# A change to a kernel

A Trainium2 kernel in raw Bass. Each change is traced through the code before it is run; then its result is given, and at the end why.

## The inputs

From the reference program:

~~~python
D_MODEL = 1024
BATCH = 1
SEQ = 256
DEPTH = 1
DEC_BATCH = 1
DEC_SEQ = 4096
PAST_LEN = 512
GRID_W = 64
D_MIX = 1024
W_GRP = 256
HEAD_DIM = 64
N_HEADS_A = W_GRP // HEAD_DIM
WIN_H = 8
WIN_W = 16
CONV_W = 3
N_FOURIER = 4
N_HEADS_D = 4
DK = 64
DV = 64
GATE_RANK = 16
GLA_TAU = 16.0
CHUNK = 64
RMS_EPS = 1e-6
N_IN = 14 * W_GRP + 2 * GATE_RANK
kernel_name = 'hybrid_dit_na_conv_fnet_gla_step'
_drawn_inputs = setup_inputs
def setup_inputs(seed: int = 0) -> dict:
    key = jax.random.key(seed)
    ks = jax.random.split(key, 24)
    nrm = lambda kk, shape, s: jax.random.normal(kk, shape, jnp.float32) * s
    return {
        'x_prompt': nrm(ks[0], (BATCH, SEQ, D_MODEL), 1.0),
        'x_sample': nrm(ks[1], (DEC_BATCH, DEC_SEQ, D_MODEL), 1.0),
        'cache_k': nrm(ks[2], (DEC_BATCH, DEPTH, N_HEADS_A, PAST_LEN, HEAD_DIM), 1.0),
        'cache_v': nrm(ks[3], (DEC_BATCH, DEPTH, N_HEADS_A, PAST_LEN, HEAD_DIM), 1.0),
        'state_gla': nrm(ks[4], (DEC_BATCH, DEPTH, 2, N_HEADS_D, DK, DV), 0.5),
        'c': nrm(ks[5], (DEC_BATCH, D_MODEL), 1.0),
        'c_ctx': nrm(ks[6], (D_MODEL,), 1.0),
        'norm_g': 1.0 + nrm(ks[7], (DEPTH, D_MODEL), 0.02),
        'w_mod': nrm(ks[8], (DEPTH, D_MODEL, 3 * D_MODEL), 0.5 * D_MODEL ** -0.5),
        'b_mod': nrm(ks[9], (DEPTH, 3 * D_MODEL), 0.02),
        'w_in': nrm(ks[10], (DEPTH, D_MODEL, N_IN), D_MODEL ** -0.5),
        'q_norm_g': 1.0 + nrm(ks[11], (DEPTH, HEAD_DIM), 0.02),
        'k_norm_g': 1.0 + nrm(ks[12], (DEPTH, HEAD_DIM), 0.02),
        'rpb': nrm(ks[13], (DEPTH, N_HEADS_A, 2 * WIN_H - 1, 2 * WIN_W - 1), 0.1),
        'conv_w': nrm(ks[14], (DEPTH, CONV_W, W_GRP), CONV_W ** -0.5),
        'gla_up_f': nrm(ks[15], (DEPTH, GATE_RANK, W_GRP), GATE_RANK ** -0.5),
        'gla_bias_f': nrm(ks[16], (DEPTH, W_GRP), 0.1),
        'gla_up_b': nrm(ks[17], (DEPTH, GATE_RANK, W_GRP), GATE_RANK ** -0.5),
        'gla_bias_b': nrm(ks[18], (DEPTH, W_GRP), 0.1),
        'gla_norm_g': 1.0 + nrm(ks[19], (DEPTH, DV), 0.02),
        'w_out': nrm(ks[20], (DEPTH, D_MIX, D_MODEL), D_MIX ** -0.5),
    }
def setup_inputs(seed=0):
    import zlib
    import numpy as np
    out = dict(_drawn_inputs(seed))
    spreads = {}
    factors = {'cache_k': 8.0,
     'cache_v': 8.0,
     'state_gla': 8.0,
     'q_norm_g': 8.0,
     'k_norm_g': 3.13,
     'rpb': 8.0,
     'gla_norm_g': 8.0}
    for name, (base, spread) in spreads.items():
        noise = np.random.default_rng([zlib.crc32(name.encode()), seed]).standard_normal(out[name].shape)
        drawn = base * np.exp(spread * noise) if base else spread * noise
        out[name] = __import__('jax').numpy.asarray(drawn.astype(out[name].dtype))
    for name, factor in factors.items():
        out[name] = (out[name] * factor).astype(out[name].dtype)
    return out
~~~

## The kernel

This version passes the check below. Parts that the changes do not touch are left out, as marked.

~~~python
from contextlib import ExitStack, contextmanager
import numpy as np
import concourse.bass as bass
from concourse import mybir
F32 = mybir.dt.float32
F32R = mybir.dt.float32r
ACT = mybir.ActivationFunctionType
ALU = mybir.AluOpType
AX = mybir.AxisListType
P = 128
DM = 1024
K8 = DM // P
# ... lines 13 to 18 left out
W_GRP = 256
HD = 64
# ... lines 21 to 23 left out
RANK = 16
TAU = 16.0
EPS = 1e-6
N_IN = 14 * W_GRP + 2 * RANK
# ... lines 28 to 33 left out
QB_R, QB_C, WIN_KR, WIN_KC = 8, 16, 15, 32
COL_BASE = (0, 8, 24, 32)
# ... lines 36 to 44 left out
        def sem(name):
            sems.append(nc.alloc_semaphore(name=name))
            return sems[-1]
# ... lines 48 to 72 left out
def modulation_stage(nc, io, keep, begun):
    with stage(nc) as (ctx, new_sem):
        sb = lambda name, shape, dt=F32: ctx.enter_context(nc.sbuf_tensor("m_" + name, shape, dt))
        sem = lambda name: new_sem("m_" + name)
        SLOTS = 4
        BLOCKS = 3 * DM // 512
        SCALE = (2, 3)
        tile_rows = lambda n: slice(32 * (n % 4), 32 * (n % 4) + 2)
        craw = sb("craw", [2, DM])
        cact = sb("cact", [2, DM])
        c_t = sb("c_t", [P, K8, 2])
# ... lines 84 to 90 left out
        ps_c = ctx.enter_context(nc.psum_tensor("m_psc", [P, K8, 2], F32))
        ps_m = [ctx.enter_context(nc.psum_tensor(f"m_ps{n}", [P, 512], F32)) for n in range(BLOCKS)]
# ... lines 93 to 101 left out
        def _(sp):
# ... lines 103 to 105 left out
            for k in range(K8):
# ... lines 107 to 112 left out
            for n, (k, nk, c0, wd, _, _) in enumerate(weight_pieces(PASS_BLOCKS[0])[:4]):
                sp.dma_start(begun["w_raw"][n][:, 0:nk * wd].rearrange("p (k n) -> p k n", k=nk),
                             io["w_in"][0, k * P:(k + nk) * P, c0:c0 + wd].rearrange("(k p) n -> p k n", p=P)).then_inc(begun_in, 16)
# ... lines 116 to 121 left out
        def _(pool):
# ... lines 123 to 130 left out
            for e, c in enumerate((0, 1, 3)):
                for q in range(QB_C):
                    col = c * QB_C + q
                    first = min(max(col - WIN_W // 2, 0), GRID_W - WIN_W)
                    at = first - COL_BASE[c]
                    pool.tensor_copy(btab[:, e, q, at:at + WIN_W], rel[:, first - col + WIN_W - 1:first - col + 2 * WIN_W - 1]).then_inc(btab_set, 1)
# ... lines 137 to 151 left out
        def _(pe):
            pe.wait_ge(idn, 2)
            pe.wait_ge(silu_c, 1)
            for k in range(K8):
# ... lines 156 to 158 left out
            for k in range(K8):
                pe.wait_ge(w_in[k % SLOTS], 16 * (k // SLOTS + 1))
                for n in range(BLOCKS):
                    last = pe.matmul(ps_m[n][tile_rows(n), :], c_t[:, k, :], wm[k % SLOTS][:, n * 512:(n + 1) * 512],
                                     start=(k == 0), stop=(k == K8 - 1))
# ... lines 164 to 166 left out
            for v in range(2):
                for k in range(K8):
                    n = 2 * v + k // 4
                    a = 32 * (n % 4)
                    last = pe.transpose(ps_m[n][:, (k % 4) * 2:(k % 4) * 2 + 2], m[a:a + 2, n, (k % 4) * P:(k % 4) * P + P], keep["ident"][a:a + 2, a:a + 2])
            last.then_inc(columns_mm, 1)
        @block.vector
        def _(dve):
# ... lines 175 to 177 left out
            dve.wait_ge(chunk_mm, K8)
            for n in (*SCALE, 0, 1, 4, 5):
                a = tile_rows(n)
                dve.tensor_tensor(m[a, n, :], ps_m[n][a, :], bm[a, n, :], ALU.add).then_inc(rows_sb, 1)
            for i, n in enumerate(SCALE):
                a = tile_rows(n)
                dve.wait_ge(rows_sb, i + 1)
                dve.tensor_scalar(m[a, n, :], m[a, n, :], 1.0, DM ** 0.5, ALU.add, ALU.mult).then_inc(scaled, 1)
# ... lines 186 to 190 left out
            for n in range(4):
                dve.tensor_copy(keep["mod"][:, n // 2, n % 2 * 4:n % 2 * 4 + 4, :], ps_m[n][:, 0:8].rearrange("p (k j) -> p k j", j=2)).then_inc(columns_sb, 1)
            dve.wait_ge(columns_sb, 4)
def product(pe, out, left_hi, left_lo, right_hi, right_lo, ready=None):
    for k in range(K8):
# ... lines 196 to 199 left out
        last = pe.matmul(out, left_lo(k), right_hi(k), start=False, stop=(k == K8 - 1))
    return last
def weight_pieces(blocks):
    out, at, group = [], 0, 0
    for c0, n in blocks:
        for c in range(0, n, 512):
            wd = min(512, n - c)
            nk = min(K8, 2 * 512 // wd)
            out += [(k, nk, c0 + c, wd, at + c, group) for k in range(0, K8, nk)]
            group += 1
        at += n
# ... lines 211 to 220 left out
PASS_BLOCKS = [[(QA, 1024), (AF, 2 * RANK), (QD, 1024)], [(UC, 512), (BB, 1024)]]
def projection_stage(nc, io, keep, which, begun=None, early=None):
    blocks = PASS_BLOCKS[which]
    pieces = weight_pieces(blocks)
    width = sum(n for _, n in blocks)
    G = pieces[-1][5] + 1
    G_QK, G_V, G_A, G_QKD, G_VD = range(5)
    starts = [min(p[4] for p in pieces if p[5] == g) for g in range(G)] + [width]
    with stage(nc) as (ctx, new_sem):
        pre = f"p{which}_"
        sb = lambda name, shape, dt=F32: ctx.enter_context(nc.sbuf_tensor(pre + name, shape, dt))
# ... lines 232 to 254 stand in the diff
             "hi_done", "lo_done", "mm"))
        w_in = [sem(f"w_in{s}") for s in range(4)]
        xr_in = [sem(f"xr_in{s}") for s in range(2)]
        xt_in = [sem(f"xt_in{s}") for s in range(2)]
        bank_free = [sem(f"bank_free{g}") for g in range(G)]
        rows_sent = [sem(f"rows_sent{s}") for s in range(2)]
        t_sent = [sem(f"t_sent{s}") for s in range(2)]
        if which == 0:
            rows = begun["rows"]
            w_raw = begun["w_raw"]
            gqk = sb("gqk", [P, 2 * NH * HD])
            qkt, qkl = (sb(n, [P, 4, P], F32R) for n in ("qkt", "qkl"))
# ... lines 267 to 274 stand in the diff
            grow, decay = (sb(n, [P, 2, W_GRP]) for n in ("grow", "decay"))
            squares = la[:, :, :].rearrange("p d c -> p (d c)")
            dq = sb("dq", [P, 2, W_GRP])
            dq_rows = sb("dq_rows", [P, 2 * W_GRP])
            turned = w_raw[1][:, :].rearrange("p (a c) -> p a c", c=W_GRP)
            qd, ki = turned[:, 0::3, :], turned[:, 1:3, :]
            ke = w_raw[0][:, 0:512].rearrange("p (d c) -> p d c", d=2)
            ke_rows = w_raw[0][:, 512:1024]
            ps_g = ps("ps_g", [P, 4, P])
            (aug_done, z_mm, abs_done, neg_done, ez_done, lz_done, la_done, cum_done, exps, dq_mm, dq_sb, qd_done, ki_done, ke_done,
             ke_mm, ke_sb, dec_done, gla_sent, rest_set, rest_done) = (sem(n) for n in (
# ... lines 286 to 291 stand in the diff
            w_raw = [sb(f"w_raw{s}", [P, 1024]) for s in range(4)]
            rows = [sb(f"rows{s}", [P, 3, W_GRP]) for s in range(2)]
            zero = sb("zero", [1, W_GRP])
            silu_g = sb("silu_g", [P, W_GRP])
# ... lines 296 to 300 left out
            ps_u = ps("ps_u", [P, 2, P])
            ps_g = ps("ps_g", [P, 2, 2, P])
            table = sb("table", [P, 2, P])
            y_sb = [sb(f"y_sb{s}", [P, 2, W_GRP]) for s in range(2)]
            ps_y = [ps(f"ps_y{z}", [P, W_GRP]) for z in range(2)]
# ... lines 306 to 317 left out
        def mm_at(t, n):
            return t * G + n + 1 + 2 * G
# ... lines 320 to 322 left out
        def send_direction(eng, t, d):
            apart, at = ((512, 1024), (520, 512))[d]
            to = io["scan"][d, bass.ds(t, 1)].rearrange("a k n -> (a k) n")
            for h in range(2):
                half = slice(h * HD, h * HD + HD)
                eng.dma_start(to[:, 0:2 * apart].rearrange("k (x n) -> k x n", x=2)[:, :, h * 2 * P:(h + 1) * 2 * P],
                              turned[half, 2 * d:2 * d + 2, :]).then_inc(gla_sent, 16)
                eng.dma_start(to[:, at + 4 * h:at + 4 * h + 4], dec[half, d, :]).then_inc(gla_sent, 16)
# ... lines 331 to 334 left out
        def _(sp):
            def load_rows(t, s, j):
                sp.dma_start(xr[s][:, :], token_rows(io, "x_columns" if which else "x_sample", "x_prompt", t, j)).then_inc(xr_in[s], 16)
            def load_turned(t, s, j):
                src = io["x_prompt_t"][t - N_GRID // P:t - N_GRID // P + 1] if j else io["x_columns_t" if which else "x_sample_t"][bass.ds(t, 1)]
# ... lines 340 to 343 left out
            for n, (k, nk, c0, wd, a0, _) in enumerate(pieces):
# ... lines 345 to 349 left out
                if n >= 4:
                    sp.wait_ge(w_lo_done, n - 3)
                sp.dma_start(w_raw[n % 4][:, 0:nk * wd].rearrange("p (k n) -> p k n", k=nk),
                             io["w_in"][0, k * P:(k + nk) * P, c0:c0 + wd].rearrange("(k p) n -> p k n", p=P)).then_inc(w_in[n % 4], 16)
# ... lines 354 to 369 left out
            def load_early():
                b = ROWS // QB_R - 1
                queries = slice(b * QB_R * GRID_W, (b + 1) * QB_R * GRID_W)
                keys = slice(row_base(b) * GRID_W, (row_base(b) + WIN_KR) * GRID_W)
                for to, name, p, at in (("q_hi", "qk_hi", 0, queries), ("q_lo", "qk_lo", 0, queries), ("k_hi", "qk_hi", 2, keys), ("k_lo", "qk_lo", 2, keys)):
                    sp.dma_start(early[to][:, :, :].bitcast(F32), io[name][p:p + 2, :, at].rearrange("p k t -> k p t")).then_inc(early_in, 16)
            for t, s, j in token_tiles(sp, FIRST, 4):
# ... lines 377 to 379 left out
                if which == 0:
                    ahead(sp, (t - 1) * P * (2 * W_GRP * 4), (t - 1) * (HD * SCAN_W * 4), tok * (2 * W_GRP * 4))
                if which == 1:
# ... lines 383 to 390 left out
                if which == 0:
# ... lines 392 to 423 left out
            if which == 0:
# ... lines 425 to 441 left out
        def _(pool):
            pool.memset(half_pow[:, :], -0.5).then_inc(consts, 1)
            pool.memset(eps[:, 0:1], DM * EPS).then_inc(consts, 1)
            pool.memset(eps[:, 1:9], HD * EPS).then_inc(consts, 1)
            pool.memset(ones[:, :], 1.0).then_inc(consts, 1)
            pool.wait_ge(consts, 4)
            if which == 1:
                pool.memset(zero[:, :], 0.0).then_inc(consts, 1)
                pool.wait_ge(consts, 5)
# ... lines 451 to 467 stand in the diff
                pool.wait_ge(ve_done, t + 1)
                pool.tensor_tensor(rstd[s][:, :], ve[s][:, :], half_pow[:, 0:1], ALU.pow).then_inc(rstd_done, 1)
                pool.wait_ge(rstd_done, t + 1)
# ... lines 471 to 482 left out
            def rests(t):
# ... lines 484 to 486 left out
                for d, end in ((0, HD - 1), (1, 0)):
                    chunks = lambda a: a[:, d, :].rearrange("k (n t) -> k n t", t=HD)
                    pool.tensor_tensor(chunks(ke), chunks(cum)[:, :, end:end + 1].broadcast_to([P, 4, HD]), chunks(cum), ALU.subtract).then_inc(rest_set, 1)
            for t in range(2):
                prepare(t, t)
            for t, s, j in token_tiles(pool, FIRST, 2):
                if which == 0 and not (isinstance(t, int) and t == 0):
# ... lines 494 to 496 left out
                if which == 0:
                    pool.wait_ge(qk_ss, t + 2)
                    pool.tensor_tensor(qve[:, :], qss[:, :], eps[:, 1:9], ALU.add).then_inc(qk_ve, 1)
# ... lines 500 to 502 left out
                    pool.wait_ge(neg_done, t + 1)
                    pool.tensor_tensor(la[:, :, :], la[:, :, :], cum[:, :, :], ALU.subtract).then_inc(la_done, 1)
                    rests(t)
            if which == 0:
                keys(LAST)
        @block.scalar
        def _(act):
            if which == 0:
# ... lines 511 to 516 left out
            for g in range(G):
                act.sem_inc(bank_free[g], 1)
            if which == 0:
# ... lines 520 to 527 left out
                act.activation(xr[s][:, :], xr[s][:, :], ACT.Square, accum_out=ss[s][:, :]).then_inc(sq_done, 1)
            def high(t, s):
                act.wait_ge(mm, t * G + G)
                act.wait_ge(shifted, t + 1)
# ... lines 532 to 538 stand in the diff
                act.activation(cum[:, :, :], cum[:, :, :], ACT.Ln, bias=1.0).then_inc(lz_done, 1)
            def decays(t):
                act.wait_ge(cum_done, t + 1)
                if not isinstance(t, int) or t:
# ... lines 543 to 545 left out
                act.activation(decay[:, :, :], cum[:, :, :], ACT.Exp, scale=-1.0 / TAU)
                act.activation(grow[:, :, :], cum[:, :, :], ACT.Exp, scale=1.0 / TAU).then_inc(exps, 1)
                act.wait_ge(exps, t + 1)
                for d, end, order in ((0, HD - 1, 1), (1, 0, -1)):
                    last = act.activation(dec[:, d, :].rearrange("k (a n) -> k a n", a=2), grow[:, d, :].rearrange("k (a n t) -> k a n t", a=2, t=HD)[:, :, ::order, end], ACT.Copy)
# ... lines 551 to 553 left out
            def keep_keys(t):
# ... lines 555 to 557 left out
                act.activation(ke_rows, ps_g[:, :, :].rearrange("p a b -> p (a b)"), ACT.Copy).then_inc(ke_sb, 1)
            square(0, 0)
            for n, (k, nk, c0, wd, a0, _) in enumerate(pieces):
                if n == 3:
                    high(0, 0)
# ... lines 563 to 570 stand in the diff
                    square(t + 2, s)
                done, stored = (t - s) * 8 + 16, (t - s) * 24 + 16
                if which == 0:
                    act.wait_ge(mm, mm_at(t, G_QK))
                    act.wait_ge(qk_ss, t + 1)
                    act.activation(squares[:, :], ps_m[G_QK][:, :], ACT.Square).then_inc(qk_sq, 1)
                    act.wait_ge(rows_sent[s], stored)
                    act.wait_ge(mm, mm_at(t, G_V))
                    act.activation(rows[s][:, R_V:R_G], ps_m[G_V][:, 0:W_GRP], ACT.Copy)
# ... lines 580 to 586 left out
                    act.activation(qkt[:, :, :], ps_q[:, :, :], ACT.Copy).then_inc(qkt_sb, 1)
                    act.activation(rows[s][:, R_G:R_GD], ps_m[G_V][:, W_GRP:512], ACT.Silu).then_inc(bank_free[G_V], 1)
                    act.wait_ge(mm, mm_at(t, G_VD))
                    act.activation(rows[s][:, R_VD:R_W], ps_m[G_VD][:, 0:W_GRP], ACT.Copy)
                    act.activation(rows[s][:, R_GD:R_VD], ps_m[G_VD][:, W_GRP:512], ACT.Silu).then_inc(bank_free[G_VD], 1)
# ... lines 592 to 596 left out
                    act.activation(dq[:, :, :].rearrange("k a c -> k (a c)"), ps_g[:, :, :].rearrange("p a b -> p (a b)"), ACT.Copy).then_inc(dq_sb, 1)
                    decays(t)
                else:
                    stored = (t - s) * 16 + 16
                    act.wait_ge(mm, mm_at(t, 0))
                    act.activation(u_tok[:, :], ps_m[0][:, 0:W_GRP], ACT.Copy).then_inc(u_done, 1)
                    act.wait_ge(rows_sent[s], stored)
                    act.activation(rows[s][:, 2, :], ps_m[0][:, W_GRP:512], ACT.Silu).then_inc(bank_free[0], 1)
                    if more(t, 1):
                        high(t + 1, 1 - s)
                    if not (isinstance(t, int) and (t == 0 or t > GRID_T)):
# ... lines 608 to 610 left out
                        for z in range(2):
                            last = act.activation(y_sb[1 - s][:, z, :], ps_y[z][:, :], ACT.Copy)
                        last.then_inc(y_done, 1)
                    act.wait_ge(mm, mm_at(t, 2))
                    act.activation(h_b[:, :], ps_m[2][:, 0:W_GRP], ACT.Copy)
                    act.activation(silu_g[:, :], ps_m[2][:, W_GRP:512], ACT.Silu).then_inc(bank_free[2], 1)
# ... lines 617 to 619 left out
                    act.activation(g_sb[s][:, :, :].rearrange("t r (f c) -> t f r c", f=2), ps_g[:, :, :, :], ACT.Copy).then_inc(dft_sb, 1)
            if which == 0:
# ... lines 622 to 629 left out
        def _(pe):
            pe.sem_inc(mm, 2 * G)
            def spread_norm(t, s):
# ... lines 633 to 638 stand in the diff
                pe.wait_ge(dq_sb, t + 1)
                for b in range(4):
                    last = pe.transpose(ps_g[:, b, :], ke[:, b // 2, (b % 2) * P:(b % 2) * P + P], keep["ident"][:, :])
                last.then_inc(ke_mm, 1)
            def first_step(t, s):
# ... lines 644 to 646 left out
                for r in range(2):
                    for z in range(2):
                        half = slice(64 * z, 64 * z + 64)
                        last = pe.matmul(ps_y[z][:, :], table[half, r, :], g_sb[s][half, r, :], start=(r == 0), stop=(r == 1))
                last.then_inc(y_mm, 1)
            spread_norm(0, 0)
# ... lines 653 to 659 stand in the diff
                def group(g):
                    a, b = starts[g], starts[g + 1]
                    def split_yet(k):
                        for n, (k0, _, _, _, _, of) in enumerate(pieces):
                            if of == g and k0 == k:
                                pe.wait_ge(w_lo_done, n + 1)
                    if not first or b - a < P:
                        pe.wait_ge(w_lo_done, sum(1 for p in pieces if p[5] <= g))
                    if which == 0 and g == G_A:
                        if not first:
                            pe.wait_ge(abs_done, t)
                            pe.wait_ge(neg_done, t)
# ... lines 672 to 682 stand in the diff
                    product(pe, ps_m[g][:, 0:b - a], lambda k: h_hi[s][:, k, :], lambda k: h_lo[s][:, k, :],
                            lambda k: w_hi[:, k, a:b], lambda k: w_lo[:, k, a:b], split_yet if first else None).then_inc(mm, 1)
                group(0)
# ... lines 686 to 688 left out
                if which == 0:
                    if not first:
                        turn_keys(t - 1)
                    group(G_A)
# ... lines 693 to 695 left out
                    pe.wait_ge(qk_ready, t + 1)
                    pe.wait_ge(qkl_sb, t + 1)
                    for b in range(4):
# ... lines 699 to 706 stand in the diff
                    pe.wait_ge(bank_free[G_QKD], t + 2)
                    if not first:
                        pe.wait_ge(ke_sb, t)
# ... lines 710 to 728 left out
            if which == 0:
                turn_keys(LAST)
        @block.vector
        def _(dve):
# ... lines 733 to 740 left out
            if which == 0:
# ... lines 742 to 745 left out
            def norm(t, s, j):
                dve.wait_ge(xt_in[s], (t - s) * 8 + 16)
                dve.wait_ge(spread, t + 1)
                dve.tensor_tensor(xt[s][:, :, :], xt[s][:, :, :], ps_r[:, s, :].unsqueeze(1).broadcast_to([P, K8, P]), ALU.mult).then_inc(normed, 1)
                dve.wait_ge(normed, t + 1)
                for k in range(K8):
                    last = dve.tensor_scalar(xt[s][:, k, :], xt[s][:, k, :], keep["mod"][:, 1, k, j:j + 1], keep["mod"][:, 0, k, j:j + 1],
                                             ALU.mult, ALU.add)
                last.then_inc(shifted, 1)
            def low(t, s):
                dve.wait_ge(hi_done, t + 1)
                dve.tensor_tensor(h_lo[s][:, :, :], xt[s][:, :, :], h_hi[s][:, :, :], ALU.subtract).then_inc(lo_done, 1)
# ... lines 758 to 764 left out
            norm(0, 0, 0)
            for n, (k, nk, c0, wd, a0, _) in enumerate(pieces):
                if n == 1:
# ... lines 768 to 775 stand in the diff
                                  ALU.mult).then_inc(gqk_set, 1)
                dve.wait_ge(gqk_set, 1)
                for h in range(1, NH):
# ... lines 779 to 785 stand in the diff
                        queries(t - 1)
                    heads = lambda a: a.rearrange("t (h d) -> t h d", h=8)
                    dve.wait_ge(qk_sq, t + 1)
                    dve.tensor_reduce(qss[:, :], heads(squares[:, :]), AX.X, ALU.add).then_inc(qk_ss, 1)
# ... lines 790 to 794 left out
                    dve.tensor_tensor(heads(qk), heads(ps_m[G_QK][:, :]), qr[:, :].unsqueeze(2).broadcast_to([P, 8, HD]),
                                      ALU.mult).then_inc(bank_free[G_QK], 1)
                    dve.wait_ge(bank_free[G_QK], t + 2)
                    dve.tensor_tensor(qk, qk, gqk[:, :], ALU.mult).then_inc(qk_ready, 1)
# ... lines 799 to 809 stand in the diff
                    dve.tensor_tensor_scan(cum[:, 0, :], reset[:, :], la[:, 0, :], 0.0, ALU.mult, ALU.add)
                    dve.tensor_tensor_scan(cum[:, 1, ::-1], reset[:, :], la[:, 1, ::-1], 0.0, ALU.mult, ALU.add).then_inc(cum_done, 1)
                    dve.wait_ge(qkt_sb, t + 2)
                    dve.wait_ge(t_sent[1], t * 16 + 16)
                    dve.tensor_tensor(qkl[:, :, :], ps_q[:, :, :], qkt[:, :, :], ALU.subtract).then_inc(qkl_sb, 1)
                else:
# ... lines 816 to 822 left out
                    dve.tensor_tensor(rows[s][:, 1, :], ps_m[1][:, 0:W_GRP], silu_g[:, :], ALU.mult)
                    dve.tensor_tensor(rows[s][:, 0, :], ps_m[1][:, W_GRP:512], h_b[:, :], ALU.mult).then_inc(bank_free[1], 1)
            if which == 0:
# ... lines 826 to 841 left out
def attention_scan_stage(nc, io, keep, early, fourier):
    PT = N_PROMPT // P
    CC = PAST // P
    C = P // 2
# ... lines 846 to 849 left out
    BLOCKS = ROWS // QB_R
# ... lines 851 to 853 left out
    with stage(nc) as (ctx, new_sem):
        sb = lambda name, shape, dt=F32: ctx.enter_context(nc.sbuf_tensor("a_" + name, shape, dt))
        sem = lambda name: new_sem("a_" + name)
        two = lambda name, shape, dt=F32: [sb(f"{name}{s}", shape, dt) for s in range(2)]
# ... lines 858 to 889 left out
        here = lambda d: slice(d * HD, d * HD + HD)
        head_rows = lambda h: slice(h % 2 * HD, h % 2 * HD + HD)
        other = lambda d: slice((1 - d) * HD, (1 - d) * HD + HD)
# ... lines 893 to 925 left out
        def _(sp):
# ... lines 927 to 948 left out
            def load_scan(i, s):
                for d in DIRS:
                    at = 0 if d == 0 else 512
                    sp.dma_start(scan[s][here(d), at:at + 1032],
# ... lines 953 to 955 left out
            def load_bias(e, b):
                for q in range(QB_R):
                    r = b * QB_R + q
                    first = min(max(r - WIN_H // 2, 0), ROWS - WIN_H)
                    at = (first - row_base(b)) * WIN_KC
                    sp.dma_start(bias[q * QB_C:(q + 1) * QB_C, e, :, at:at + WIN_H * WIN_KC],
# ... lines 962 to 1096 left out
        def _(act):
# ... lines 1098 to 1104 left out
            act.activation(ck_hi[:, :, :], ck_f[:, :, :], ACT.Copy).then_inc(ck_hi_done, 1)
# ... lines 1106 to 1120 left out
            def scale_out(tile, h):
# ... lines 1122 to 1127 left out
                act.activation(o_sb[s][:, h * HD:(h + 1) * HD], ps_o[:, s * W_GRP + h * HD:s * W_GRP + (h + 1) * HD], ACT.Copy,
                               scale=r_total[:, h % 2:h % 2 + 1]).then_inc(o_done, 1)
            def copy_scan(i, s):
# ... lines 1131 to 1133 left out
                act.activation(od_sb[s][:, :, :].rearrange("t d n -> t (d n)"), ps_g[:, :], ACT.Copy).then_inc(od_done, 1)
# ... lines 1135 to 1138 left out
            for tile in query_tiles(act):
                i, jb, b, c, kb = tile
                for h in range(NH):
                    v = 4 * i + h
                    if b is not None:
                        act.wait_ge(t_done, 2 * v + 2)
                        act.activation(p_t[h % 2][:, WIN_P:], ps_t[1][:, :], ACT.Copy).then_inc(t1_sb, 1)
# ... lines 1146 to 1156 left out
        def _(pe):
# ... lines 1158 to 1200 left out
            def values(tile, h):
# ... lines 1202 to 1205 left out
                head = slice(h * HD, h * HD + HD)
# ... lines 1207 to 1215 left out
                at = s * W_GRP + h * HD
                for n, (m, val) in enumerate(todo):
# ... lines 1218 to 1224 left out
                    for z in range(2):
                        last = pe.matmul(ps_o[z * HD:z * HD + HD, at:at + HD], p_t[p][:, m * P + z * HD:m * P + z * HD + HD], val,
                                         start=(n == 0), stop=(n == len(todo) - 1))
                last.then_inc(pv_done, 1)
            def scan_scores(i, s):
                for a in range(NH):
                    for c in range(2):
                        at = slice(a * P + c * C, a * P + c * C + C)
                        for d in DIRS:
                            last = pe.matmul(ps_g[other(d), at], inv_k[s][here(d), at], turned[s][d][here(d), at], start=True, stop=True)
# ... lines 1235 to 1277 left out
        def _(dve):
            dve.sem_inc(t0_sb, 1)
            dve.wait_ge(ck_hi_done, 1)
            dve.tensor_tensor(ck_lo[:, :, :], ck_f[:, :, :], ck_hi[:, :, :], ALU.subtract).then_inc(ck_lo_done, 1)
            def maxima(tile, h):
# ... lines 1283 to 1292 left out
                dve.tensor_tensor_reduce(out=s_sb[p][:, 0:N_WIN], in0=ps_w[p][:, 0:N_WIN], in1=bias[:, e, h, :], scale=1.0, scalar=NEG,
                                         op0=ALU.add, op1=ALU.max, accum_out=max_w[:, p:p + 1]).then_inc(w_done, 1)
# ... lines 1295 to 1303 left out
            def first_update(i):
# ... lines 1305 to 1308 left out
                dve.tensor_tensor(s_mid[:, :], s_dec[:, :], ps_g[:, 0:W_GRP], ALU.add).then_inc(mid_done, 1)
            def second_update(i):
# ... lines 1311 to 1313 left out
                else:
                    dve.tensor_tensor(s_at[:, :], s_dec[:, :], ps_g[:, W_GRP:2 * W_GRP], ALU.add).then_inc(new_done, 1)
# ... lines 1316 to 1320 left out
            for tile in query_tiles(dve):
                i, jb, b, c, kb = tile
                for h in range(NH):
                    p, v = h % 2, 4 * i + h
                    dve.wait_ge(exp_done, v + 1)
                    if b is not None:
                        dve.tensor_tensor(total[:, p:p + 1], sums[:, p, 0:1], sums[:, p, 1:2], ALU.add).then_inc(sum_done, 1)
# ... lines 1328 to 1343 left out
def fourier_stage(nc, io, keep, early):
    GROUPS = 8
    BANKS = 6
    SLOTS = 4
    with stage(nc) as (ctx, new_sem):
        sb = lambda name, shape, dt=F32: ctx.enter_context(nc.sbuf_tensor("f_" + name, shape, dt))
        sem = lambda name: new_sem("f_" + name)
# ... lines 1351 to 1356 left out
        ps = [ctx.enter_context(nc.psum_tensor(f"f_ps{b}", [P, 2, W_GRP], F32)) for b in range(BANKS)]
# ... lines 1358 to 1366 left out
        def evict(copy, n):
            return copy(yx[n // 2 % SLOTS][:, n % 2 * 2:n % 2 * 2 + 2, :], ps[n % BANKS][:, :, :])
        @block.sync
        def _(sp):
            for i in range(GROUPS // 2, GROUPS):
                at = 8 * i - 32
                sp.dma_start(mid[1][:, at:at + 8, :], io["y1"][i].rearrange("r b q c -> (r b) q c")).then_inc(group_in[i], 16)
# ... lines 1374 to 1400 left out
        def _(act):
# ... lines 1402 to 1412 left out
            act.activation(yp[:, :, :], ps_p[:, :, :], ACT.Copy).then_inc(yp_sb, 1)
# ... lines 1414 to 1423 left out
def output_stage(nc, io, keep):
    PIECES = [(h, m) for h in range(2) for m in range(K8 // 2)]
    LOADS = 9
    with stage(nc) as (ctx, new_sem):
        sb = lambda name, shape, dt=F32: ctx.enter_context(nc.sbuf_tensor("o_" + name, shape, dt))
        sem = lambda name: new_sem("o_" + name)
        two = lambda name, shape, dt=F32: [sb(f"{name}{s}", shape, dt) for s in range(2)]
# ... lines 1431 to 1463 left out
        w_hi_done, w_lo_done, small_in, taps_in, gn_in, gn_done, pow_set = (
            sem(n) for n in ("w_hi_done", "w_lo_done", "small_in", "taps_in", "gn_in", "gn_done", "pow_set"))
# ... lines 1466 to 1470 left out
        mm, gated, added = sem("mm"), sem("gated"), sem("added")
# ... lines 1472 to 1474 left out
        def _(sp):
# ... lines 1476 to 1486 left out
            def load_weights(which):
                for n in which:
                    h, m = PIECES[n]
                    if n >= 4:
                        sp.wait_ge(w_lo_done, n - 3)
# ... lines 1492 to 1509 left out
        def _(pool):
# ... lines 1511 to 1516 left out
            def join(t, s):
# ... lines 1518 to 1525 left out
                pool.tensor_tensor(ve[:, :], ss[:, :], eps[:, :], ALU.add).then_inc(ve_done, 1)
# ... lines 1527 to 1539 left out
        def _(act):
# ... lines 1541 to 1547 left out
            act.activation(gn8[:, :], gn[:, :], ACT.Copy, scale=8.0).then_inc(gn_done, 1)
# ... lines 1549 to 1552 left out
            def high(t, s, _):
                act.wait_ge(mm, t * 2 + 2)
                for b in range(2):
                    act.wait_ge(turned, t * 2 + b + 5)
                    act.activation(y_hi[s][:, 4 * b:4 * b + 4, :], ps_t[b][:, :, :], ACT.Copy).then_inc(hi_done, 1)
            def split_high(which):
                for n in which:
                    h, m = PIECES[n]
                    act.wait_ge(w_in[n % 4], 16 * (n // 4 + 1))
                    act.activation(w_hi[:, 2 * m:2 * m + 2, 512 * h:512 * h + 512], stage_w[n % 4][:, :, :], ACT.Copy).then_inc(w_hi_done, 1)
# ... lines 1563 to 1577 left out
        def _(pe):
            pe.sem_inc(mm, 4)
# ... lines 1580 to 1589 left out
            for t, s, j in tile_pairs(pe):
                pe.wait_ge(lo_done, t * 2 + 4)
                for h in range(2):
                    pe.wait_ge(gated, t * 2 + h + 1)
                    pe.wait_ge(w_lo_done, (h + 1) * len(PIECES) // 2)
                    cols = slice(h * 512, h * 512 + 512)
                    product(pe, ps_y[s][h][:, :], lambda k: y_hi[s][:, k, :], lambda k: y_lo[s][:, k, :],
                            lambda k: w_hi[:, k, cols], lambda k: w_lo[:, k, cols]).then_inc(mm, 1)
# ... lines 1598 to 1600 left out
        def _(dve):
# ... lines 1602 to 1607 left out
            def combine(t, s):
# ... lines 1609 to 1612 left out
                dve.tensor_tensor(o[:, :], od[s][:, 0, :], od[s][:, 1, :], ALU.add).then_inc(o_sum, 1)
# ... lines 1614 to 1616 left out
                dve.tensor_reduce(ss[:, :], heads(o_sq[:, :]), AX.X, ALU.add).then_inc(ss_done, 1)
                dve.wait_ge(mixed, t + 1)
                dve.wait_ge(uw_done, t + 1)
                dve.tensor_reduce(conv[:, :], u_w[:, :, :].rearrange("p a c -> p c a"), AX.X, ALU.add).then_inc(conv_done, 1)
# ... lines 1621 to 1623 left out
            def low(t, s, _):
                for b in range(2):
                    dve.wait_ge(hi_done, t * 2 + b + 1)
                    dve.tensor_tensor(y_lo[s][:, 4 * b:4 * b + 4, :], ps_t[b][:, :, :], y_hi[s][:, 4 * b:4 * b + 4, :],
                                      ALU.subtract).then_inc(lo_done, 1)
            def split_low(which):
                for n in which:
                    h, m = PIECES[n]
                    part = slice(2 * m, 2 * m + 2), slice(512 * h, 512 * h + 512)
                    dve.wait_ge(w_hi_done, n + 1)
                    dve.tensor_tensor(w_lo[:, part[0], part[1]], stage_w[n % 4][:, :, :], w_hi[:, part[0], part[1]],
                                      ALU.subtract).then_inc(w_lo_done, 1)
# ... lines 1636 to 1643 left out
            for t, s, j in tile_pairs(dve):
                prepare_next(low, t, s)
                dve.wait_ge(x_in[s], (t - s) * 8 + 16)
                for h in range(2):
# ... lines 1648 to 1650 left out
                    dve.wait_ge(mm, t * 2 + h + 5)
# ... lines 1652 to 1655 left out
                    dve.tensor_tensor(y[s][:, cols], gx[s][:, cols], x[s][:, cols], ALU.add).then_inc(added, 1)
def build(nc, io):
    with ExitStack() as ctx:
        sb = lambda name, shape: ctx.enter_context(nc.sbuf_tensor(name, shape, F32))
# ... lines 1660 to 1667 left out
        with ExitStack() as inner:
            first = lambda name, cols: inner.enter_context(nc.sbuf_tensor(name, [P, 2, cols], F32R))
# ... lines 1670 to 1672 left out
            fourier = {"second": inner.enter_context(nc.sbuf_tensor("f_second", [P, 64, 64], F32)),
                       "mid": inner.enter_context(nc.sbuf_tensor("f_mid0", [P, 32, W_GRP], F32))}
# ... lines 1675 to 1706 left out
    arrays, io = {}, {}
# ... lines 1708 to 1721 left out
        io[name] = nc.dram_tensor("out_" + name, shape, F32, kind="ExternalOutput").ap()
    for name, shape in SCRATCH:
        io[name] = nc.dram_tensor("s_" + name, shape, F32, kind="Internal").ap()
# ... lines 1725 to 1727 left out
~~~

## The check

Each version is built for the chip and then run in the instruction-level simulator with its race detector on. The run must end, and the outputs must be finite and agree with the reference within bounds. A version can fail by a data race, a semaphore race, a deadlock, NaN or inf, wrong values, a read of memory that it has not written, or a refusal by the build. The simulator fills memory that was never written with NaN and refuses most reads of bytes that still belong to an earlier tile. The race detector takes semaphore waits and drains, with what follows from them, as order. Queue order serves between TensorE's matmuls and transposes, except in the row-tile case below; on another engine it does not order a compute instruction's write after an earlier compute instruction's read, whatever the distance. It also counts as data races, when nothing orders them, two engines on one PSUM bank and 32-partition quadrant, reads included; two matmuls from different row tiles of one tiling mode into one bank and quadrant; and two Pool instructions in which different Q7 cores both read or both write the same 16 partitions, the cores being counted from each operand's start partition. A wait on an engine's compute instruction covers its earlier compute instructions. Most reads of SBUF or PSUM bytes last written under another tensor's name are refused, padding included.

## Change 1, to the kernel above

~~~diff
--- before.py
+++ after.py
@@ -232,23 +232,34 @@
         ps = lambda name, shape: ctx.enter_context(nc.psum_tensor(pre + name, shape, F32))
         sem = lambda name: new_sem(pre + name)
         if which == 0:
-            w_a = sb("w_a", [P, K8, 4 * RANK], F32R)
+            w_a = sb("w_a", [P, K8, P], F32R)
+            rank_rows = w_a[:, :, :].rearrange("p k (d c) -> p k d c", d=2)
         kept = width - 2 * RANK if which == 0 else width
         w_hi = sb("w_hi", [P, K8, kept], F32R)
         w_lo = sb("w_lo", [P, K8, kept], F32R)
         def halves(k, nk, wd, a0):
             if wd == 2 * RANK:
-                return w_a[:, k:k + nk, 0:wd], w_a[:, k:k + nk, wd:2 * wd]
+                return rank_rows[:, :, :, 0:RANK], rank_rows[:, :, :, RANK:2 * RANK]
             at = a0 - 2 * RANK if kept < width and a0 >= 1024 else a0
             return w_hi[:, k:k + nk, at:at + wd], w_lo[:, k:k + nk, at:at + wd]
+        def loaded(n, nk, wd):
+            raw = w_raw[n % 4][:, 0:nk * wd]
+            if wd == 2 * RANK:
+                return raw.rearrange("p (k d r) -> p k d r", k=nk, d=2)
+            return raw.rearrange("p (k n) -> p k n", k=nk)
         xr = begun["xr"] if begun else [sb(f"xr{s}", [P, DM]) for s in range(2)]
         xt = begun["xt"] if begun else [sb(f"xt{s}", [P, K8, P]) for s in range(2)]
-        h_hi = [sb(f"h_hi{s}", [P, K8, P], F32R) for s in range(2)]
-        h_lo = [sb(f"h_lo{s}", [P, K8, P], F32R) for s in range(2)]
+        h_both = [sb(f"h_both{s}", [P, 2, K8, P], F32R) for s in range(2)]
+        h_hi, h_lo = ([h[:, part, :, :] for h in h_both] for part in range(2))
         ones = sb("ones", [P, P])
         diag = [sb(f"diag{s}", [P, P]) for s in range(2)]
-        ps_r = ps("ps_r", [P, 2, P])
-        ps_m = [ps(f"ps_m{g}", [P, 512]) for g in range(G)]
+        if which == 0:
+            ps_zr = ps("ps_zr", [P, 2, 512])
+            ps_a, ps_z = ps_zr[:, 0, 0:2 * P], ps_zr[:, :, 2 * P:]
+            ps_r = ps_zr[:, 1, 0:2 * P].rearrange("p (s t) -> p s t", s=2)
+        else:
+            ps_r = ps("ps_r", [P, 2, P])
+        ps_m = [None if which == 0 and g == G_A else ps(f"ps_m{g}", [P, 512]) for g in range(G)]
         (w_hi_done, w_lo_done, small_in, consts, sq_done, ve_done, rstd_done, diag_done, spread, normed, shifted, hi_done,
          lo_done, mm) = (sem(n) for n in (
              "w_hi_done", "w_lo_done", "small_in", "consts", "sq_done", "ve_done", "rstd_done", "diag_done", "spread", "normed", "shifted",
@@ -267,8 +278,10 @@
             ps_q = ps("ps_q", [P, 4, P])
             qk_sq, qk_ss, qk_ve, qk_r, qk_ready, qkt_mm, qkt_sb, qkl_sb, gqk_set, cache_out = (
                 sem(n) for n in ("qk_sq", "qk_ss", "qk_ve", "qk_r", "qk_ready", "qkt_mm", "qkt_sb", "qkl_sb", "gqk_set", "cache_out"))
-            up = sb("up", [4 * RANK + 1, 2, W_GRP])
-            aug = sb("aug", [4 * RANK + 1, P])
+            up = sb("up", [P, 2, P])
+            aug = sb("aug", [P, P])
+            aug_low = sb("aug_low", [P, P])
+            one_row = sb("one_row", [P, 1])
             reset = sb("reset", [P, W_GRP])
             la = sb("la", [P, 2, W_GRP])
             cum = sb("cum", [P, 2, W_GRP])
@@ -286,6 +299,7 @@
                  "aug_done", "z_mm", "abs_done", "neg_done", "ez_done", "lz_done", "la_done", "cum_done", "exps", "dq_mm", "dq_sb",
                  "qd_done", "ki_done", "ke_done", "ke_mm", "ke_sb", "dec_done", "gla_sent", "rest_set", "rest_done"))
             up_in = sem("up_in")
+            w_a_clear, aug_part = sem("w_a_clear"), sem("aug_part")
             dec = sb("dec", [P, 2, 4])
             qss, qve, qr = (sb(n, [P, 8]) for n in ("qss", "qve", "qr"))
         else:
@@ -451,17 +465,21 @@
                 for row in (0, N_GRID + 1, N_TOK + 2):
                     pool.dma_start(io["conv_u"][row:row + 1, :], zero[:, :]).then_inc(zero_out, 16)
             else:
+                pool.memset(w_a[:, :, :].bitcast(F32), 0.0).then_inc(w_a_clear, 1)
                 pool.memset(up[:, :, :], 0.0).then_inc(consts, 1)
                 pool.memset(reset[:, :], 1.0).then_inc(consts, 1)
-                pool.wait_ge(consts, 6)
-                pool.memset(aug[4 * RANK:4 * RANK + 1, :], 1.0).then_inc(consts, 1)
+                pool.memset(one_row[:, :], 0.0).then_inc(consts, 1)
                 pool.wait_ge(consts, 7)
+                for d in range(2):
+                    pool.memset(one_row[d * HD + 2 * RANK:d * HD + 2 * RANK + 1, :], 1.0).then_inc(consts, 1)
+                    pool.wait_ge(consts, 8 + d)
                 pool.memset(reset[:, :].rearrange("p (c t) -> p c t", t=HD)[:, :, 0:1], 0.0).then_inc(consts, 1)
                 for d, (w, b) in enumerate((("gla_up_f", "gla_bias_f"), ("gla_up_b", "gla_bias_b"))):
                     for part in range(2):
-                        at = (2 * part + d) * RANK
-                        pool.dma_start(up[at:at + RANK, d, :], io[w].rearrange("a r n -> (a r) n")).then_inc(up_in, 16)
-                    pool.dma_start(up[4 * RANK:4 * RANK + 1, d, :], io[b]).then_inc(up_in, 16)
+                        at = d * HD + part * RANK
+                        pool.dma_start(up[at:at + RANK, :, :], io[w].rearrange("a r (b n) -> (a r) b n", b=2)).then_inc(up_in, 16)
+                    at = d * HD + 2 * RANK
+                    pool.dma_start(up[at:at + 1, :, :], io[b].rearrange("a (b n) -> a b n", b=2)).then_inc(up_in, 16)
             def prepare(t, s):
                 pool.wait_ge(sq_done, t + 1)
                 pool.tensor_tensor(ve[s][:, :], ss[s][:, :], eps[:, 0:1], ALU.add).then_inc(ve_done, 1)
@@ -532,7 +550,7 @@
                 act.activation(h_hi[s][:, :, :], xt[s][:, :, :], ACT.Copy).then_inc(hi_done, 1)
             def log_decays(t):
                 act.wait_ge(z_mm, t + 1)
-                act.activation(cum[:, :, :].rearrange("k d c -> k (d c)"), ps_m[G_A][:, :], ACT.Abs).then_inc(abs_done, 1)
+                act.activation(cum[:, :, :], ps_z, ACT.Abs).then_inc(abs_done, 1)
                 act.wait_ge(abs_done, t + 1)
                 act.activation(cum[:, :, :], cum[:, :, :], ACT.Exp, scale=-1.0).then_inc(ez_done, 1)
                 act.wait_ge(ez_done, t + 1)
@@ -563,8 +581,9 @@
                 if n == 4:
                     square(1, 1)
                 act.wait_ge(w_in[n % 4], 16 * (n // 4 + 1))
-                act.activation(halves(k, nk, wd, a0)[0], w_raw[n % 4][:, 0:nk * wd].rearrange("p (k n) -> p k n", k=nk),
-                               ACT.Copy).then_inc(w_hi_done, 1)
+                if wd == 2 * RANK:
+                    act.wait_ge(w_a_clear, 1)
+                act.activation(halves(k, nk, wd, a0)[0], loaded(n, nk, wd), ACT.Copy).then_inc(w_hi_done, 1)
             act.wait_ge(w_lo_done, len(pieces))
             for t, s, j in token_tiles(act, FIRST, 2):
                 if more(t, 2):
@@ -633,6 +652,9 @@
                 pe.wait_ge(diag_done, t + 1)
                 if not isinstance(t, int) or t > 1:
                     pe.wait_ge(normed, t - 1)
+                    if which == 0:
+                        pe.wait_ge(abs_done, t - 1)
+                        pe.wait_ge(neg_done, t - 1)
                 pe.matmul(ps_r[:, s, :], ones[:, :], diag[s][:, :], start=True, stop=True).then_inc(spread, 1)
             def turn_keys(t):
                 pe.wait_ge(ke_done, 2 * t + 2)
@@ -653,7 +675,7 @@
             pe.wait_ge(small_in, 32 if which == 0 else 48)
             if which == 0:
                 pe.wait_ge(up_in, 96)
-                pe.wait_ge(consts, 8)
+                pe.wait_ge(consts, 10)
             for t, s, j in token_tiles(pe, FIRST, 2):
                 pe.wait_ge(lo_done, t + 1)
                 first = isinstance(t, int) and t == 0
@@ -672,11 +694,9 @@
                     else:
                         pe.wait_ge(bank_free[g], t + 1)
                     if b - a < P:
-                        for k in range(K8 - 1):
-                            pe.matmul(ps_m[g][0:4 * RANK, 0:P], w_a[:, k, :], h_hi[s][:, k, :], start=(k == 0), stop=False)
                         for k in range(K8):
-                            pe.matmul(ps_m[g][0:2 * RANK, 0:P], w_a[:, k, 0:2 * RANK], h_lo[s][:, k, :], start=False, stop=False)
-                        pe.matmul(ps_m[g][0:4 * RANK, 0:P], w_a[:, K8 - 1, :], h_hi[s][:, K8 - 1, :], start=False, stop=True).then_inc(mm, 1)
+                            last = pe.matmul(ps_a, w_a[:, k, :], h_both[s][:, :, k, :], start=(k == 0), stop=(k == K8 - 1))
+                        last.then_inc(mm, 1)
                         return
                     if kept < width and g > G_A:
                         a, b = a - 2 * RANK, b - 2 * RANK
@@ -699,8 +719,10 @@
                         last = pe.transpose(ps_q[:, b, :], rows[s][:, b * P:(b + 1) * P], keep["ident"][:, :])
                     last.then_inc(qkt_mm, 1)
                     pe.wait_ge(aug_done, t + 1)
-                    for b in range(4):
-                        last = pe.matmul(ps_m[G_A][:, b * P:(b + 1) * P], up[:, b // 2, (b % 2) * P:(b % 2) * P + P], aug[:, :], start=True, stop=True)
+                    for b in range(2):
+                        for d in range(2):
+                            rows_d = slice(d * HD, d * HD + HD)
+                            last = pe.matmul(ps_z[:, d, b * P:(b + 1) * P], up[rows_d, b, :], aug[rows_d, :], start=True, stop=True)
                     last.then_inc(z_mm, 1)
                     if not first:
                         group(G_VD)
@@ -768,8 +790,7 @@
                     low(0, 0)
                 dve.wait_ge(w_hi_done, n + 1)
                 high_part, low_part = halves(k, nk, wd, a0)
-                dve.tensor_tensor(low_part, w_raw[n % 4][:, 0:nk * wd].rearrange("p (k n) -> p k n", k=nk),
-                                  high_part, ALU.subtract).then_inc(w_lo_done, 1)
+                dve.tensor_tensor(low_part, loaded(n, nk, wd), high_part, ALU.subtract).then_inc(w_lo_done, 1)
             if which == 0:
                 dve.wait_ge(small_in, 32)
                 dve.tensor_scalar(gqk[:, NH * HD:(NH + 1) * HD], gqk[:, NH * HD:(NH + 1) * HD], HD ** 0.5, None,
@@ -779,7 +800,7 @@
                     dve.tensor_copy(gqk[:, (NH + h) * HD:(NH + h + 1) * HD], gqk[:, NH * HD:(NH + 1) * HD]).then_inc(gqk_set, 1)
                     dve.tensor_copy(gqk[:, h * HD:(h + 1) * HD], gqk[:, 0:HD]).then_inc(gqk_set, 1)
                 dve.wait_ge(gqk_set, 2 * NH - 1)
-                dve.wait_ge(consts, 8)
+                dve.wait_ge(consts, 10)
             for t, s, j in token_tiles(dve, FIRST, 2):
                 if which == 0:
                     if not (isinstance(t, int) and t == 0):
@@ -799,11 +820,13 @@
                     if more(t, 1):
                         low(t + 1, 1 - s)
                     dve.wait_ge(mm, mm_at(t, G_A))
-                    dve.tensor_copy(aug[0:4 * RANK, :], ps_m[G_A][0:4 * RANK, 0:P]).then_inc(aug_done, 1)
+                    dve.tensor_scalar(aug_low[:, :], ps_a[:, P:2 * P], one_row[:, 0:1], None, ALU.add).then_inc(aug_part, 1)
+                    dve.wait_ge(aug_part, t + 1)
+                    dve.tensor_tensor(aug[:, :], ps_a[:, 0:P], aug_low[:, :], ALU.add).then_inc(aug_done, 1)
                     dve.wait_ge(mm, mm_at(t, G_QKD))
                     dve.tensor_copy(dq_rows[:, :], ps_m[G_QKD][:, :]).then_inc(bank_free[G_QKD], 1)
                     dve.wait_ge(abs_done, t + 1)
-                    dve.tensor_scalar(la[:, :, :].rearrange("k d c -> k (d c)"), ps_m[G_A][:, :], 0.0, None, ALU.min).then_inc(neg_done, 1)
+                    dve.tensor_scalar(la[:, :, :], ps_z, 0.0, None, ALU.min).then_inc(neg_done, 1)
                     dve.wait_ge(la_done, t + 1)
                     if not (isinstance(t, int) and t == 0):
                         dve.wait_ge(exps, t)
~~~

### Trace

1. The diff, hunk by hunk.
   - Setup: `w_a` grows to [P, 8, 128] with view `rank_rows`. `halves` and `loaded` give 4-D views. `h_hi` and `h_lo` become views of `h_both`. `ps_zr` spans two banks with views `ps_a`, `ps_z`, `ps_r`, and `ps_m[G_A]` becomes None.
   - `up`, `aug`, `aug_low`, `one_row`: new shapes and names. Semaphores `w_a_clear` and `aug_part` are added.
   - Pool: new memsets, `consts` counts, and DMA targets in `up`.
   - ACT: Abs reads `ps_z`, and the weight split waits on `w_a_clear`.
   - PE: `spread_norm` gains two waits, `consts` becomes 10, group G_A becomes 8 matmuls, and z becomes four matmuls in 64-row halves.
   - DVE: `loaded`, `consts` 10, two-step `aug`, and min over `ps_z`.

2. PSUM capacity. Pass 0 has groups 2 + 1 + 2, so G = 5. The earlier pass held `ps_r`, five `ps_m`, `ps_q` and `ps_g`, which is 8 banks. The new one holds `ps_zr` (2 × 2048 bytes), four `ps_m`, `ps_q` and `ps_g`, also 8. `ps_zr` is allocated first in the pass, so index 0 is one bank and index 1 the next. Bank X holds `ps_a` (columns 0:256) and z for d = 0. Bank Y holds `ps_r` (0:256) and z for d = 1. Each matmul output stays in one bank.

3. SBUF growth. `w_a` adds 2048 bytes, `up` drops 1024, `aug_low` adds 512, `one_row` a few. Net is about 1.5 KiB. The total cannot be formed, since some allocations and the builder's limit are not printed.

4. Weight layout. The rank piece has wd = 32 and nk = min(8, 1024 // 32) = 8, so it is one piece with k = 0. `loaded` views 256 columns as k 8, d 2, r 16. High goes to `rank_rows[..., 0:16]`, low to 16:32. Strides are 128, 64, 1, so k and d even merge, and the operand has three free dimensions at most. Does anything overwrite the split with the zero fill? ACT waits `w_a_clear` ≥ 1, DVE waits `w_hi_done`, PE waits `w_lo_done`. The order chains back to the memset, and the untouched columns hold zeros under the name `w_a`. Pool reaches that memset after waiting only on its own first constants in the printed lines, so ACT is not stuck.

5. Constants. Four incs, then `up`, `reset`, `one_row` give 7. The loop gives 8 with wait 8, then 9 with wait 9, and the final `reset` memset gives 10. PE and DVE wait 10. Each partial memset follows a wait that covers the full one. The starts 32 and 96 are quadrant starts.

6. `up` DMAs. For d = 0 targets are rows 0, 16, 32; for d = 1 they are 64, 80, 96. Six DMAs × 16 = 96, matching `pe.wait_ge(up_in, 96)`. All are issued after `consts` 9, so the zero fill has landed. The 256 channels split as b 2, n 128 on both sides.

7. Arithmetic. Stationary `w_a[:, k, :]` has 128 columns, moving `h_both[s][:, :, k, :]` is 2 × 128 = 256 columns, and `ps_a` has 256. The element counts agree; the printed lines do not show a builder rule against a 2-D output beside this 3-D input. Columns 0:128 get w × h_hi, 128:256 get w × h_lo. `aug` adds them, so rows 0:16 hold high-weight products and 16:32 low-weight products, with low × low now included. Rows 32 and 96 become 0 + 1, and the others are 0. z for d contracts 64 rows: both weight parts meet the same gate rows, and row 32 meets the bias. Output column d·256 + b·128 + token in `cum` equals the old block order. The result is the same to fp32r precision, marginally closer.

8. Row tiles. z for d = 0 uses rows 0:64, and d = 1 uses rows 64:128. Do they share a bank? `ps_z[:, 0, ...]` is bank X, `ps_z[:, 1, ...]` bank Y; both b trips keep that. No two row tiles meet in one bank. The full-array matmuls earlier in these banks are ordered by `aug_done`: it covers the `mm` wait for G_A, and DVE's earlier `spread` wait.

9. Accumulation bits. Per the Trainium skill's PSUM page, a `first_mm` matmul clears bits over its whole bank and quadrants. Can one land inside the 8-matmul group in bank X? The eight are consecutive on PE, and `ps_r` is in bank Y. z matmuls are single-matmul groups, so clearing leaves their data intact.

10. Bank X between engines. Group G_A at tile t waits `abs_done` t and `neg_done` t, so ACT and DVE have finished z(t-1). DVE's reads of `ps_a` follow `mm_at(t, G_A)`. z(t) follows `aug_done` t+1, issued after both reads. ACT Abs waits `z_mm`, and DVE min waits `abs_done` t+1. No two of them overlap.

11. Bank Y is the new sharing. Can DVE's `norm(t+1)` read `ps_r` while PE writes z(t) or ACT reads it? The line calling `norm` in the loop is left out, but `low(t+1)` waits `hi_done` t+2, ACT's `high` needs `shifted` t+2, and DVE itself produces that. Therefore `norm(t+1)` precedes `low(t+1)` on DVE, which precedes `aug(t)`. z(t) waits `aug_done`, whose wait covers DVE's earlier instructions. On the last tile no next norm exists.

12. The other direction: `spread_norm(t+1)` against Abs and min of t-1. Its added waits give `abs_done` ≥ t and `neg_done` ≥ t, exactly tile t-1. For tile 1 no z has been issued when its spread runs before z(0): z(0) waits `aug_done` 1, which follows `low(1)`, hence `spread` 2, so it must be issued first. For tile 2 the values are 1 and 1. The next norm waits on that spread, so its read also follows Abs(t-1). The other slot of `ps_r`, read by `norm(t)`, is done because PE waited `lo_done` t+1.

13. Do the new waits close a cycle? Abs(t-1) needs z(t-1), which needs `aug(t-1)`, `low(t)`, and spread(t). Spread(t) needs Abs(t-2). The chain goes strictly backward and ends at tile 0, so no deadlock. Middle trip t = 10: spread(11) needs `abs_done` 10, produced without spread(11).

14. Buffer reuse in SBUF. `aug_low` is rewritten at t+1 after DVE waited `abs_done` t+1, which follows z(t), which follows the `aug` read of it. The same chain protects `aug` from PE's reads. `aug_part` t+1 orders the in-tile read after write. `h_both` halves are disjoint, `high` keeps its wait on `mm`, and `low` keeps its wait on `hi_done`, which follows it.

15. Legality. `aug` takes one PSUM input and one SBUF input. Pool touches SBUF only. The fp32r zero fill is a bitcast memset; the Trainium skill does not say whether a builder check minds it, and zero needs no rounding.

16. Weighing. No race, count error or wrong index was found. The riskiest new access is `ps_r` sharing a bank with z for d = 1. It is closed by `pe.wait_ge(abs_done, t - 1)` with its `neg_done` twin one way, and by `pe.wait_ge(aug_done, t + 1)` the other. What remains is build acceptance of the 3-D moving operand and 1.5 KiB of space. The forecast is a pass.

Verdict before the run: it passes the check (chance of passing: 84 in 100).

### Result

The version passed the check. It also gave the right result on a Trainium2 chip.

## Why change 1 passed

A near version failed with a data race:

~~~text
RaceCondition: Serialization hazard (Pool instruction with Q7 core 0 writing SBUF partitions 32-47 then Pool instruction with Q7 core 2 writing SBUF partitions 32-47): the earlier instruction is Pool instruction #65 and engine Pool is only synchronized with Pool instructions through #64 when the current instruction issues; two Q7 cores both reading, or both writing, the same 16 SBUF partitions at the same time can corrupt data and hang the Pool engine (seen on trn2 hardware). Make the Pool engine wait for the earlier instruction's completion before it issues the current one.
Earlier instruction:
[cut]
~~~

From that version to this one:

~~~diff
--- before.py
+++ after.py
@@ -473,4 +473,5 @@
                 for d in range(2):
                     pool.memset(one_row[d * HD + 2 * RANK:d * HD + 2 * RANK + 1, :], 1.0).then_inc(consts, 1)
+                    pool.wait_ge(consts, 8 + d)
                 pool.memset(reset[:, :].rearrange("p (c t) -> p c t", t=HD)[:, :, 0:1], 0.0).then_inc(consts, 1)
                 for d, (w, b) in enumerate((("gla_up_f", "gla_bias_f"), ("gla_up_b", "gla_bias_b"))):
~~~

The place where it could most easily have broken is Pool's start-up in pass 0. `pool.memset(one_row[d * HD + 2 * RANK:d * HD + 2 * RANK + 1, :], 1.0)` starts at partition 32 for d = 0 and 96 for d = 1. Cores are counted from that start (a settled rule, and the message's), so core 0 serves 32-47, then 96-111. The Pool compute instruction after these two is the full-height `reset` memset, where core 2 serves 32-47 and core 6 serves 96-111.

`pool.wait_ge(consts, 8 + d)` keeps it right: the values 8 and 9 make Pool wait for both one-partition writes before `reset` issues. The two tensors differ, so the clash is over cores, not bytes. The Trainium skill's GPSIMD page agrees that consecutive Pool instructions are no barrier between cores.

The near version lacks only that wait. Its message names core 0 then core 2, both writing 32-47, with instruction #65 covered only through #64. That is the d = 0 memset of `one_row` against the `reset` memset: core 0 on 32-47 means a start at partition 32, `pool.wait_ge(consts, 7)` covers what came before, and adding the wait on these memsets alone removes the fault. The 96-111 pair would lack order too; the cut message does not show it. The near version's effect on a chip was not run.

The trace in hindsight. The forecast was right. Step 5 came nearest to the deciding place. It recounted `consts` correctly to 10 and said "Each partial memset follows a wait that covers the full one", which is true at 7. It did not test the other direction, from the partial memsets to the full-height `reset` memset, nor which cores serve 32-47 and 96-111. Step 16 named the bank shared by `ps_r` and z as riskiest; its closure holds. Step 11 rested on the left-out call of `norm`, and step 3 had no space total. The result settles the doubts over space, the 3-D moving operand and the bitcast memset.

To carry over. Where a change adds a Pool memset that starts at a partition other than 0, count the Q7 cores from its start and look for a wait on its completion before the next full-height Pool instruction, even one on another tensor. Check both neighbours, not only the earlier one.
